# A change to a kernel

A Trainium2 kernel in raw Bass. Each change is traced through the code before it is run; then its result is given, and at the end why.

## The inputs

From the reference program:

~~~python
D_MODEL = 1024
BATCH = 1
SEQ = 512
DEPTH = 1
D_RNN = 1536
LRU_HEADS = 16
LRU_HEAD_DIM = D_RNN // LRU_HEADS
CONV_WIDTH = 4
LRU_C = 8.0
D_S5 = D_MODEL
S5_GROUP = 16
S5_GROUPS = D_S5 // S5_GROUP
S5_STATE = 64
S5_CHUNK = 128
SPLITS = (D_RNN, 2 * D_RNN, 2 * D_RNN + D_S5, 2 * D_RNN + D_S5 + D_MODEL)
D_IN = 2 * D_RNN + D_S5 + 2 * D_MODEL
N_EXPERTS = 64
TOP_K = 8
N_EXPERT_GROUPS = 8
TOPK_GROUPS = 4
D_EXPERT = 256
ROUTED_SCALE = 2.5
EXPERT_CHUNK = 8
D_PLE = 256
LN_EPS = 1e-5
ALPHA = (2 * DEPTH) ** 0.25
BETA = (8 * DEPTH) ** -0.25
kernel_name = 'hybrid_rglru_s5_moe_deepnorm'
~~~

The reference program's inputs, by name, type and shape:

~~~text
x: float32 [1, 512, 1024]
p: float32 [1, 1, 512, 256]
w_in: float32 [1, 1024, 6144]
conv_w: float32 [1, 4, 1536]
conv_b: float32 [1, 1536]
lru_wa: float32 [1, 16, 96, 96]
lru_ba: float32 [1, 16, 96]
lru_wx: float32 [1, 16, 96, 96]
lru_bx: float32 [1, 16, 96]
lru_lambda: float32 [1, 1536]
w_lru_out: float32 [1, 1536, 1024]
s5_a_re: float32 [1, 64, 64]
s5_a_im: float32 [1, 64, 64]
s5_b_re: float32 [1, 64, 64, 16]
s5_b_im: float32 [1, 64, 64, 16]
s5_c_re: float32 [1, 64, 16, 64]
s5_c_im: float32 [1, 64, 16, 64]
s5_d: float32 [1, 1024]
s5_log_dt: float32 [1, 64]
w_glu: float32 [1, 1024, 2048]
b_glu: float32 [1, 2048]
w_out: float32 [1, 1024, 1024]
ln1_g: float32 [1, 1024]
ln1_b: float32 [1, 1024]
router_w: float32 [1, 1024, 64]
router_bias: float32 [1, 64]
moe_w_gate: float32 [1, 64, 1024, 256]
moe_w_up: float32 [1, 64, 1024, 256]
moe_w_down: float32 [1, 64, 256, 1024]
shared_w_gate: float32 [1, 1024, 256]
shared_w_up: float32 [1, 1024, 256]
shared_w_down: float32 [1, 256, 1024]
ple_w: float32 [1, 256, 1024]
ple_gate_w: float32 [1, 1024, 1024]
ple_gate_b: float32 [1, 1024]
ln2_g: float32 [1, 1024]
ln2_b: float32 [1, 1024]
~~~

## The kernel

This version passes the check below. Parts that the changes do not touch are left out, as marked.

~~~python
import concourse.bass as bass
from concourse import mybir
from contextlib import ExitStack
import math
P = 128
T = 512
TT = T // P
D = 1024
KD = D // P
D_RNN = 1536
MR = D_RNN // P
NB = 4
ML = MR // NB
CB = ML * P
HD = 96
# ... lines 16 to 19 left out
NC = T // L
# ... lines 21 to 33 left out
OV = (T * K - E) // SL
NT = E + OV
LEVELS = (T - 1) // SL
NOROW = 2 * T
# ... lines 38 to 50 left out
def decoder_layer(nc, A, out):
# ... lines 52 to 59 left out
    with ctx:
        COLS = 53200
        arena = ctx.enter_context(nc.sbuf_tensor("arena", [P, COLS], f32))
        arena_at = nc.sbuf_base - 4 * COLS
        banks = [ctx.enter_context(nc.psum_tensor(f"bank{i}", [P, 512], f32)) for i in range(8)]
        def dram(name, shape, dt=f32):
            return nc.dram_tensor(name, shape, dt, kind="Internal").ap()
        u_dram = dram("u_dram", (T, D))
        k_dram = dram("k_dram", (NB, GB, GP, (2 * L - 1) * GP))
        x1_dram = dram("x1_dram", (T, D))
        acc_dram = dram("acc_dram", (T, D))
        def sem(name):
            return ctx.enter_context(nc.semaphore(name))
        top = [0]
        def at(off, cols, rows_=P):
            assert off + cols <= COLS, (off, cols)
            return arena[0:rows_, off:off + cols]
        def new(cols, rows_=P):
            off = top[0]
            top[0] += cols
            return at(off, cols, rows_)
        def part(name, off, n, width):
            assert off % 8 == 0 and off + n * width <= COLS
            t = nc.alloc_sbuf_tensor_at(name, (P, n * width), f32r, offset=arena_at + 4 * off)
            return t[:, :].rearrange("p (k t) -> p k t", k=n)
# ... lines 85 to 88 left out
        def tile_parts(name, offs):
            return [part(f"{name}{k}", o, 1, T)[:, 0] for k, o in enumerate(offs)]
        ident = new(P)
        ones = new(P)
        strict = new(P)
        chan = new(112)
        c_lru = new(2 * MR)
        lnt = new(8 * MR)
        eps_t = new(8)
        x_off = top[0]
        xT = new(KD * T).rearrange("p (k t) -> p k t", k=KD)
        late = top[0]
        xH = tile_parts("x_high", [late + k * T for k in range(KD)])
        xL = tile_parts("x_low", [x_off + k * T for k in range(KD)])
        new(KD * T)
        ylru_off = top[0]
        ylru = new(MR * T).rearrange("p (m t) -> p m t", m=MR)
        ys_off = top[0]
        ysT = new(KD * T).rearrange("p (m t) -> p m t", m=KD)
        mid = top[0]
        wa_at = [mid + m * 2 * KD * P for m in range(ML)]
        new(ML * 2 * KD * P)
# ... lines 111 to 116 stand in the diff
        rr = new(ML * T).rearrange("p (m t) -> p m t", m=ML)
        ii = new(ML * T).rearrange("p (m t) -> p m t", m=ML)
        aa = new(ML * T).rearrange("p (m t) -> p m t", m=ML)
        s5_off = top[0]
        bT = new(2 * GP * NQ).rearrange("p (c q j) -> p c q j", c=2, j=GP)
        cT = new(2 * GP * NQ).rearrange("p (c q j) -> p c q j", c=2, j=GP)
        pw = new((L + 1) * 2 * NQ).rearrange("p (j c q) -> p j c q", j=L + 1, c=2)
        misc = new(5 * NQ).rearrange("p (v q) -> p v q", v=5)
        dT = new(G, GP)
        dI = new(GB * GP, GP).rearrange("p (g j) -> p g j", g=GB)
        qc_off = top[0]
        Q = new(2 * QB * (L + 1) * GP).rearrange("p (c q j o) -> p c q j o", c=2, q=QB, j=L + 1)
        r_off = top[0]
        R = new(2 * QB * P).rearrange("p (c q x) -> p c q x", c=2, q=QB)
        uy_off = top[0]
        U2 = at(uy_off, L * GB * GP, NC).rearrange("p (l x) -> p l x", l=L)
        Y2 = U2
        new(L * GB * GP)
        Kp = at(r_off, GB * (2 * L - 1) * GP, GP).rearrange("p (g x) -> p g x", g=GB)
        rt_off = top[0]
# ... lines 137 to 142 stand in the diff
        new(2 * QB * NC + 4 * QB - 4 * NQ)
        Et = at(ys_off, NB * 2 * QB * NC).rearrange("p (b c q n) -> p b c q n", b=NB, c=2, q=QB)
        hp_off = top[0]
        hp = new(2 * QB * (NC + 1)).rearrange("p (c q n) -> p c q n", c=2, q=QB)
        mag = new(QB * NC).rearrange("p (q n) -> p q n", q=QB)
        tq = QB * (L + 1) * GP
        tmp_off = top[0]
        new(2 * tq)
        tA = at(tmp_off, tq)
        tB = at(tmp_off + tq, tq)
        t5 = [at(tmp_off + n * QB * NC, QB * NC).rearrange("p (q n) -> p q n", q=QB) for n in range(4)]
        te4 = [at(ylru_off + (ML + 2 * n) * T, NQ * NC // 2).rearrange("p (b q n) -> p b q n", b=NB, q=QB) for n in range(4)]
        wu = at(ylru_off, KD * D).rearrange("p (k c) -> p k c", k=KD)
        xtok0 = at(r_off, TT * D).rearrange("p (t d) -> p t d", t=TT)
        usb = at(rt_off, TT * D).rearrange("p (t d) -> p t d", t=TT)
        braw = at(lru_off, 2 * NS * 2 * GP, NQ).rearrange("p (c x j) -> p c x j", c=2, j=GP)
        craw = [at(o, GP * P, NQ).rearrange("p (j x) -> p j x", j=GP) for o in (lru_off + 4096, ylru_off + 8192)]
        rows = at(tmp_off, P, 112)
# ... lines 161 to 169 left out
        b0 = late + (MR + KD) * T
        b1 = b0 + WB
        m_off = b0 + 2 * WB
        merged = at(m_off, KD * T).rearrange("p (m t) -> p m t", m=KD)
        sg_off = m_off + KD * T
        sg = [[at(sg_off + (5 * n + j) * T, T) for j in range(5)] for n in range(2)]
        tail = sg_off + 10 * T
        wb_at = [mid, mid + PB, tail, tail + PB]
        wb = [at(o, MR * P).rearrange("p (k c) -> p k c", k=MR) for o in wb_at]
        wb_lo = [part(f"wb_low{n}", o, MR, P) for n, o in enumerate(wb_at)]
        wb_hi = [part(f"wb_high{n}", o + MR * P, MR, P) for n, o in enumerate(wb_at)]
        lH_off = mid + 2 * PB
        lH = tile_parts("lru_high", [lH_off + k * T for k in range(MR)])
        lL = tile_parts("lru_low", [ylru_off + k * T for k in range(MR)])
        yH = tile_parts("s5_high", [s5_off + k * T for k in range(KD - 1)] + [lH_off + MR * T])
        yL = tile_parts("s5_low", [ys_off + k * T for k in range(KD)])
        x1 = at(tail, TT * D).rearrange("p (t d) -> p t d", t=TT)
        x1T = at(late + 4096, KD * T).rearrange("p (k t) -> p k t", k=KD)
# ... lines 188 to 191 left out
        pT = at(b1 + 9216, 2 * T).rearrange("p (k t) -> p k t", k=2)
# ... lines 193 to 197 left out
        gu_raw = [plain(f"gate_up{n}", o, 2 * KD, F) for n, o in enumerate(gu_at)]
# ... lines 199 to 201 left out
        dn = [plain(f"down{n}", o, 2, D) for n, o in enumerate(dn_at)]
# ... lines 203 to 206 left out
        xe_hi = part("rows_high", tail + 4096, KD, SL)
        xe_lo = part("rows_low", tail + 4096 + KD * SL, KD, SL)
        gu_hi = [part(f"gate_up_high{n}", o, 2, w)[:, :, 0:KD * F].rearrange("p w (k f) -> p w k f", k=KD)
                 for n, (o, w) in enumerate(((x_off, KD * F), (b1 + 8192, sg_off - b1 - 8192)))]
        gu_lo = [part(f"gate_up_low{n}", o, 2 * KD, F) for n, o in enumerate(gu_at)]
        heT = [at(b1 + 10240 + 512 * n, SL) for n in range(2)]
        heT_hi = [part(f"hidden_high{n}", b1 + 10336 + 512 * n, 1, SL)[:, 0] for n in range(2)]
        heT_lo = [part(f"hidden_low{n}", b1 + 10432 + 512 * n, 1, SL)[:, 0] for n in range(2)]
        dn_hi = [part(f"down_high{n}", o, 1, D)[:, 0] for n, o in enumerate((sg_off + 4 * D, m_off))]
        dn_lo = [part(f"down_low{n}", o, 1, D)[:, 0] for n, o in enumerate(dn_at)]
# ... lines 217 to 244 left out
        texcol = sc(2719, 1)
        tilef = sc(2720, TT * K).rearrange("p (t k) -> p t k", t=TT)
        inf_ = sc(2752, TT * K).rearrange("p (t k) -> p t k", t=TT)
        place, sixteens = (sc(1744 + 64 * n, 2 * TT * K).rearrange("p (v t k) -> p v t k", v=2, t=TT) for n in range(2))
        slotD = sc(400, 2 * SL, NT)
        idxT = sc(2800, NT, SL)
        gateT = sc(2906, NT, SL)
        idxcol = sc(3012, 5, SL)
        eqt = at(b0 + 6144, TT * K * E).rearrange("p (t k e) -> p t k e", t=TT, k=K)
        eqp = at(x_off, TT * K * E).rearrange("p (t k e) -> p t k e", t=TT, k=K)
        pair = at(x_off + 2048, TT * EG * EG).rearrange("p (t a b) -> p t a b", t=TT, a=EG)
        pair2 = at(x_off + 2304, TT * EG * EG).rearrange("p (t a b) -> p t a b", t=TT, a=EG)
        in_tile = [at(x_off + t * K * NT, K * NT).rearrange("p (k n) -> p k n", k=K) for t in range(TT)]
        at_slot = [at(o, 2 * K * SL).rearrange("p (v k s) -> p v k s", v=2, k=K)
                   for o in (late, late + 2 * K * SL, sg_off, b0 + 6144)]
        s_x = [sem(f"x_tile_loaded{t}") for t in range(TT)]
        names = """ple_val wu2_loaded scaled last_ready rows_added col_seen sc_col  acc_stored slot_col  U2_turned b_val  rows_loaded s5_loaded bc_loaded wu_loaded const_ready xT_put xT_act xT_dve rows_put rows_kept
            bc_put bc_kept u_put u_kept u_stored dar_ready polar_ready
# ... lines 263 to 269 stand in the diff
            x1T_put x1T_kept pT_put pT_kept router_put score_ready mask_ready rows_zeroed
            picks_ready table_put table_kept tokT_put idx_ready ple_put pg_biased pg_sig ple_done
            sh_put sh_silu sh_hid sh_hT_put sh_hT sh_y_put sh_done texp_ready
            xT_e_put xT_e_high xT_e_low g_e_put silu_e hid_e hT_e_put hT_e_kept y_e_put y_e_act y_e_dve
             hT_e_high dn_e_high dn_e_low
             gu_e_high gu_e_low
             o_w         o_y_kept o_put o_act o_dve
            over_done out_ready out_stored""".split()
        S = {n: sem(n) for n in names}
        s_w = [sem(f"weights_loaded{n}") for n in range(4)]
        s_wgu = [sem(f"expert_in{u}") for u in range(4)]
        s_wdn = [sem(f"expert_down{u}") for u in range(4)]
        s_gath = [sem(f"rows_gathered{u}") for u in range(4)]
        def need(eng, name, v):
            if v > 0:
                eng.wait_ge(S[name], v)
        def wait(eng, s, v):
            if not isinstance(v, int) or v > 0:
                eng.wait_ge(s, v)
        block = ctx.enter_context(nc.Block())
        def bc(ap, axis, n):
            shape = list(ap.shape)
            shape.insert(axis, n)
            return ap.unsqueeze(axis).to_broadcast(shape)
        w_in, w_glu, w_lo, w_out = A["w_in"][0], A["w_glu"][0], A["w_lru_out"][0], A["w_out"][0]
        x_tok = A["x"][0].rearrange("(t p) d -> p t d", p=P)
        w_in_k = w_in.rearrange("(p k) c -> p k c", k=KD)
        w_glu_k = w_glu.rearrange("(k p) c -> p k c", p=P)
        w_lo_k = w_lo.rearrange("(k p) c -> p k c", p=P)
        X_COL, G_COL, U_COL, GA_COL, GB_COL = 0, D_RNN, 2 * D_RNN, 2 * D_RNN + D, 2 * D_RNN + 2 * D
        PIECES = []
        for h in range(CB // HD):
            r0 = h * HD
            while r0 < (h + 1) * HD:
# ... lines 304 to 312 stand in the diff
            for t in range(TT):
                sp.dma_start(xtok0[:, t, :], x_tok[:, t, :]).then_inc(s_x[t], 16)
            srcs = [(A["conv_w"][0].rearrange("w (m p) -> (w m) p", p=P), 4 * MR)]
            srcs += [(A[n][0].rearrange("(m p) -> m p", p=P), MR) for n in ("conv_b",)]
            srcs += [(A[n][0].rearrange("h j -> (h j)").rearrange("(m p) -> m p", p=P), MR) for n in ("lru_ba", "lru_bx")]
            srcs += [(A["lru_lambda"][0].rearrange("(m p) -> m p", p=P), MR)]
            srcs += [(A["b_glu"][0].rearrange("(m p) -> m p", p=P), 2 * KD)]
            r0 = 0
            for src, n in srcs:
                sp.dma_start(rows[r0:r0 + n, :], src).then_inc(S["rows_loaded"], 16)
                r0 += n
            sp.dma_start(drow, A["s5_d"][0].rearrange("(g j) -> g j", j=GP)).then_inc(S["rows_loaded"], 16)
            sp.dma_start(p_are, A["s5_a_re"][0].rearrange("(q h) n -> q (h n)", h=2)).then_inc(S["s5_loaded"], 16)
            sp.dma_start(p_aim, A["s5_a_im"][0].rearrange("(q h) n -> q (h n)", h=2)).then_inc(S["s5_loaded"], 16)
            sp.dma_start(ldt[:, 0:2], A["s5_log_dt"][0].rearrange("(q h) -> q h", h=2)).then_inc(S["s5_loaded"], 16)
            sp.dma_start(wu[:, :, 0:512], w_in_k[:, :, U_COL:U_COL + 512]).then_inc(S["wu_loaded"], 16)
            for c, n in enumerate(("s5_b_re", "s5_b_im")):
                sp.dma_start(braw[:, c].rearrange("p x j -> p (x j)"),
                             A[n][0].rearrange("(q h) n j -> q (h n j)", h=2)).then_inc(S["bc_loaded"], 16)
            for c, n in enumerate(("s5_c_re", "s5_c_im")):
# ... lines 333 to 336 left out
            def load_a(col, b, m):
                c0 = col + b * CB + m * P
                sp.dma_start(wa[m], w_in_k[:, :, c0:c0 + P]).then_inc(s_w[m], 16)
            def load_bd(b):
                for g, n in enumerate(("lru_wa", "lru_wx")):
                    for h, i0, cnt_, t, p0 in PIECES:
                        sp.dma_start(bd[p0:p0 + cnt_, g, t, h * HD:(h + 1) * HD],
                                     A[n][0, b * (CB // HD) + h, i0:i0 + cnt_, :]).then_inc(S["bd_loaded"], 16)
# ... lines 345 to 357 left out
            for b in range(NB):
# ... lines 359 to 365 left out
                sp.dma_start(k_dram[b].rearrange("g j x -> j g x"), Kp).then_inc(S["k_stored"], 16)
                sp.wait_ge(S["k_stored"], 16 * (b + 1))
                need(sp, "Y_put", 2 * b)
# ... lines 369 to 372 left out
                if b + 1 < NB:
# ... lines 374 to 376 left out
                    sp.wait_ge(S["gates_put"], 2 * ML * (b + 1))
# ... lines 378 to 380 left out
            B_SRC = ((w_in_k, GA_COL), (w_in_k, GB_COL), (w_glu_k, D), (w_glu_k, 0))
            for n in range(5 * KD):
                m, w = divmod(n, 5)
# ... lines 384 to 390 left out
                if w < 4:
                    src, c0 = B_SRC[w]
                    sp.dma_start(wb[n % 4][:, 0:KD], src[:, :, c0 + P * m:c0 + P * (m + 1)]).then_inc(s_w[n % 4], 16)
# ... lines 394 to 402 left out
            for v, n in enumerate(("ln1_g", "ln1_b", "ln2_g", "ln2_b", "ple_gate_b")):
# ... lines 404 to 408 left out
            for w, n in enumerate(("shared_w_gate", "shared_w_up")):
# ... lines 410 to 417 left out
            def load_in(e, u, done):
                for w, src in enumerate((w_gate_e, w_up_e)):
# ... lines 420 to 468 left out
        def _(pool):
# ... lines 470 to 480 left out
            nc.gpsimd.memset(bd.rearrange("p g k c -> p (g k c)"), 0.0).then_inc(S["bd_zeroed"], 1)
            def low_part(w, lo, hi, n):
                pool.wait_ge(S["w_high"], n + 1)
                nc.gpsimd.tensor_tensor(lo, w, hi.bitcast(f32), ALU.subtract).then_inc(S["w_split"], 1)
            def low_b(n):
                nk = MR if n % 5 == 4 else KD
                low_part(wb[n % 4][:, 0:nk], wb_lo[n % 4][:, 0:nk], wb_hi[n % 4][:, 0:nk], 2 * MR + n)
            for m in range(ML):
                low_part(wa[m], wa_lo[m], wa_hi[m], m)
            for b in range(NB):
                low_part(wa[0], wa_lo[0], wa_hi[0], ML * (2 * b + 1))
                pool.wait_ge(S["u2_loaded"], 16 * (b + 1))
                if b == 0:
                    pool.wait_ge(S["u_stored"], 16)
                need(pool, "Y_put", 2 * b)
                nc.gpsimd.tensor_copy(U2g.rearrange("c g (l o) -> c l g o", l=L),
                                      U2.rearrange("c l (g o) -> c l g o", g=GB)).then_inc(S["U2_turned"], 1)
                for m in range(1, ML):
                    low_part(wa[m], wa_lo[m], wa_hi[m], ML * (2 * b + 1) + m)
                pool.wait_ge(S["RT_put"], 4 * (b + 1))
                pool.wait_ge(S["U_put"], 2 * (b + 1))
                need(pool, "K_ready", b)
                nc.gpsimd.memset(Kp[:, :, 0:(L - 1) * GP], 0.0)
# ... lines 504 to 509 stand in the diff
                    low_b(0)
                for m in range(ML):
                    pool.wait_ge(S["decay_ready"], ML * b + m + 1)
                    nc.gpsimd.tensor_tensor(ii[:, m], ii[:, m], xc[:, m], ALU.mult).then_inc(S["ix_ready"], 1)
                    pool.drain()
                    nc.gpsimd.tensor_tensor(xc[:, m], aa[:, m], aa[:, m], ALU.mult).then_inc(S["square_ready"], 1)
                if b + 1 < NB:
                    for m in range(1, ML):
                        low_part(wa[m], wa_lo[m], wa_hi[m], ML * (2 * b + 2) + m)
            for n in range(1, 5 * KD):
                low_b(n)
            pool.wait_ge(S["b_val"], 5 * KD)
            nc.gpsimd.memset(ones_e, 1.0)
            nc.gpsimd.iota(iota_e, [[1, E]], base=0, channel_multiplier=0, allow_small_or_imprecise_dtypes=True)
            nc.gpsimd.iota(e128, [[SL, E]], base=0, channel_multiplier=0, allow_small_or_imprecise_dtypes=True)
            nc.gpsimd.iota(iota_s, [[1, NDMA], [NDMA, SL // NDMA]], base=0, channel_multiplier=0,
                           allow_small_or_imprecise_dtypes=True)
# ... lines 527 to 537 left out
            def gather(e, u, n):
# ... lines 539 to 541 left out
                nc.gpsimd.indirect_dma_start(
                    out=xg[u], out_offset=None, in_=x1_dram,
                    in_offset=bass.IndirectOffsetOnAxis(ap=idxcol[:, u:u + 1].bitcast(u32), axis=0),
                    bounds_check=T - 1, oob_is_err=False).then_inc(s_gath[u], 16)
            def add_rows(buf, e, n):
# ... lines 547 to 551 left out
                nc.gpsimd.indirect_dma_start(
                    out=acc_dram, out_offset=bass.IndirectOffsetOnAxis(ap=idxcol[:, 4:5].bitcast(u32), axis=0),
                    in_=yb[buf], in_offset=None, bounds_check=T - 1, oob_is_err=False,
# ... lines 555 to 593 left out
        mm = nc.tensor.matmul
        def mm3(dst, w_hi, w_lo, v_hi, v_lo, start, stop):
            mm(dst, w_hi, v_hi, start=start, stop=False)
            mm(dst, w_hi, v_lo, start=False, stop=False)
            return mm(dst, w_lo, v_hi, start=False, stop=stop)
        @block.tensor
        def _(pe):
# ... lines 601 to 617 left out
            def u_proj(n):
                hf, t = divmod(n, TT)
# ... lines 620 to 624 left out
                for k in range(KD):
                    last = mm(banks[(5 + n) % 8][:, :], xT[:, k, t * P:(t + 1) * P], wu[:, k, hf * 512:(hf + 1) * 512],
# ... lines 627 to 643 left out
            for n, v in enumerate((8, 10, 7, 3, 2)):
# ... lines 645 to 655 left out
            def b_product(v):
                m, j = divmod(v, 5)
                pe.wait_ge(S["w_split"], 2 * MR + v + 1)
                if v == 0:
                    pe.wait_ge(S["gates_kept"], 6 * NB)
                if v == 2:
                    pe.wait_ge(S["yT_kept"], 2 * NB)
                if v >= 8:
                    pm, pj = divmod(v - 8, 5)
# ... lines 665 to 668 left out
                hi, lo = wb_hi[v % 4], wb_lo[v % 4]
                nk = MR if j == 4 else KD
                for k in range(nk):
# ... lines 672 to 674 left out
                    last = mm3(banks[v % 8][:, :], hi[:, k], lo[:, k], vh, vl, k == 0, k == nk - 1)
# ... lines 676 to 680 left out
            for b in range(NB):
                for m in range(1, ML):
                    x_proj(b, m)
                def g_proj(m):
                    if m:
                        pe.wait_ge(S["conv_done"], ML * b + m)
# ... lines 687 to 692 left out
                pe.wait_ge(S["U2_turned"], b + 1)
                if b == 0:
                    pe.wait_ge(S["powers_kept"], 1)
                need(pe, "yT_kept", 2 * b)
# ... lines 697 to 702 left out
                need(pe, "Y_kept", 4 * b)
                for n in range(2 * QB):
                    q, c = divmod(n, 2)
# ... lines 706 to 709 left out
                pe.wait_ge(S["RT_kept"], 4 * (b + 1))
                for q in range(QB):
                    for c in range(2):
                        for h in range(2):
                            hs = slice(h * NS, (h + 1) * NS)
                            last = mm(banks[4 + 2 * h + q // 4][0:GP, (q % 4) * P:(q % 4 + 1) * P],
                                      bT[hs, c, b * QB + q, :], Q[hs, c, q, 0:L, :], start=(c == 0), stop=(c == 1))
                    if q % 4 == 3:
                        last.then_inc(S["K_put"], 1)
                g_proj(1)
                pe.wait_ge(S["K_ready"], b + 1)
                for c in range(2):
                    for q in range(QB):
                        for h in range(2):
                            last = mm(banks[4 + c][h * NS:(h + 1) * NS, q * NC:(q + 1) * NC],
                                      RT[:, q, c, h * NS:(h + 1) * NS], U[:, 2 * q + h, :], start=True, stop=True)
                last.then_inc(S["S_put"], 1)
# ... lines 727 to 743 stand in the diff
                    for h in range(2):
                        mm(y_bank(h, q), U[:, 2 * q + h, :], M[:, 2 * q + h, :], start=(q % 4 == 0), stop=False)
                for j in range(2):
                    for c in range(2):
                        for q in range(4 * j, 4 * j + 4):
                            for h in range(2):
                                hs = slice(h * NS, (h + 1) * NS)
                                last = mm(y_bank(h, q), hp[hs, c, q, 0:NC], Q[hs, c, q, 1:L + 1, :],
                                          start=False, stop=(c == 1 and q % 4 == 3))
                    last.then_inc(S["Y_put"], 1)
                if b + 1 < NB:
                    pe.wait_ge(S["gates_kept"], 6 * (b + 1))
                    x_proj(b + 1, 0)
                else:
                    b_product(0)
                pe.wait_ge(S["Y_kept"], 4 * (b + 1))
                for s in range(2):
# ... lines 761 to 783 left out
            for n in range(2 * TT):
                t, hf = divmod(n, 2)
                if n >= 4:
                    pe.wait_ge(S["res_added"], n - 3)
                for k in range(KD):
                    if n == 0 and k == KD - 1:
                        pe.wait_ge(S["b_done"], KD)
                    last = mm(banks[n % 4][:, :], merged[:, k, t * P:(t + 1) * P], wout[:, k, hf * 512:(hf + 1) * 512],
# ... lines 792 to 797 left out
            def ple_gate(t):
                for hf in range(2):
# ... lines 800 to 803 left out
                    for k in range(KD):
                        last = mm(banks[hf][:, :], x1T[:, k, t * P:(t + 1) * P], pleg[:, k, hf * 512:(hf + 1) * 512],
                                  start=(k == 0), stop=(k == KD - 1))
                    last.then_inc(S["ple_put"], 1)
            def ple_value(t):
# ... lines 809 to 813 left out
                for hf in range(2):
                    for k in range(2):
                        last = mm(banks[2 + hf][:, :], pT[:, k, t * P:(t + 1) * P], plew[:, k, hf * 512:(hf + 1) * 512],
# ... lines 817 to 819 left out
            def sh_in(t):
                for k in range(KD):
                    last = mm(banks[SH_BANKS[t]][:, :], x1T[:, k, t * P:(t + 1) * P], gu[3][:, k, :, :],
                              start=(k == 0), stop=(k == KD - 1))
                last.then_inc(S["sh_put"], 1)
            def route(t):
                pe.wait_ge(S["pT_kept"], 2)
                pe.wait_ge(S["x1T_kept"], 2 * t + 2)
                for k in range(KD):
                    last = mm(banks[6][:, t * E:(t + 1) * E], x1T[:, k, t * P:(t + 1) * P], wrt[:, k, :],
                              start=(k == 0), stop=(k == KD - 1))
                return last
            def ranks():
                pe.wait_ge(S["mask_ready"], 1)
                for t in range(TT):
                    for s in range(t + 1):
                        mm(banks[7][:, t * E:(t + 1) * E], strict if s == t else ones, mask[:, s, :], start=(s == 0), stop=(s == t))
                for s in range(TT):
                    last = mm(banks[7][:, TT * E:(TT + 1) * E], ones, mask[:, s, :], start=(s == 0), stop=(s == TT - 1))
                last.then_inc(S["router_put"], 1)
            def slot_table():
                for t in range(TT):
                    pe.wait_ge(S["picks_ready"], t + 1)
                    for k in range(K):
                        last = mm(banks[6][0:NT, 0:2 * SL], in_tile[t][:, k, :], at_slot[t][:, :, k, :],
                                  start=(t == 0 and k == 0), stop=(t == TT - 1 and k == K - 1))
                mm(banks[7][0:1, 400:448], texcol, ident[:, 0:48], start=True, stop=True).then_inc(S["table_put"], 1)
# ... lines 847 to 874 left out
            def sh_turn(t):
                pe.wait_ge(S["sh_hid"], t + 1)
                need(pe, "sh_hT", t - 1)
# ... lines 878 to 881 left out
            def sh_out(t):
# ... lines 883 to 885 left out
                for hf in range(2):
                    need(pe, "sh_done", 2 * (t - 1) + hf + 1)
                    for k in range(2):
                        last = mm(banks[6 + hf][:, :], hT[t % 2][:, k, :], dn[3][:, k, hf * 512:(hf + 1) * 512],
# ... lines 890 to 914 left out
            def down(i, u):
# ... lines 916 to 920 left out
                for hf in range(2):
                    hs = slice(hf * 512, (hf + 1) * 512)
                    mm3(banks[5 + hf][0:SL, :], heT_hi[u % 2], heT_lo[u % 2], dn_hi[u % 2][:, hs], dn_lo[u % 4][:, hs], True, False)
                    last = mm(banks[5 + hf][0:SL, :], heT[u % 2], dn[u % 4][:, 1, hs], start=False, stop=True)
# ... lines 925 to 955 left out
            with pe.If(n_over > 0):
                with pe.Fori(0, OV) as i:
                    with pe.If(i < n_over):
# ... lines 959 to 966 left out
                        for k in range(KD):
                            last = mm(banks[2][0:SL, :], xgT[:, k, :], gu[0][:, k, :, :], start=(k == 0), stop=(k == KD - 1))
# ... lines 969 to 975 left out
                        for hf in range(2):
                            for k in range(2):
                                last = mm(banks[5 + hf][0:SL, :], ohT[:, k, 0:SL], dn[0][:, k, hf * 512:(hf + 1) * 512],
# ... lines 979 to 982 left out
        def _(act):
            def f(out_, in_, func, **kw):
                return nc.scalar.activation(out_, in_, func, **kw)
            for t in range(TT):
                act.wait_ge(S["xT_put"], 2 * t + 1)
                f(xT[:, 0:4, t * P:(t + 1) * P], banks[2 * t][:, :].rearrange("p (k x) -> p k x", k=4),
                  ACT.Copy).then_inc(S["xT_act"], 1)
# ... lines 990 to 999 left out
            for c in (1, 3):
                act.wait_ge(S["bc_put"], c + 1)
                f((bT if c < 2 else cT)[:, 1].rearrange("p q j -> p j q"), banks[1 + c][:, :].rearrange("p (j q) -> p j q", j=GP),
                  ACT.Copy).then_inc(S["bc_kept"], 1)
            def high_a(m, n):
                act.wait_ge(s_w[m], 16 * (n + 1))
                f(wa_hi[m], wa[m], ACT.Copy).then_inc(S["w_high"], 1)
            def high_b(n):
# ... lines 1008 to 1010 left out
                f(wb_hi[n % 4][:, 0:nk], wb[n % 4][:, 0:nk], ACT.Copy).then_inc(S["w_high"], 1)
# ... lines 1012 to 1014 left out
            for k in range(KD):
                f(xH[k], xT[:, k], ACT.Copy).then_inc(S["high_ready"], 1)
            for n in range(2 * TT):
                hf, t = divmod(n, TT)
                act.wait_ge(S["u_put"], n + 1)
                f(usb[:, t, hf * 512:(hf + 1) * 512], banks[(5 + n) % 8][:, :], ACT.Copy).then_inc(S["u_kept"], 1)
            act.wait_ge(S["lru_c_ready"], 1)
            for b in range(NB):
                for m in range(ML):
                    if m == (2 if b == 0 else 0):
                        high_a(0, 2 * b + 1)
                    ch = ML * b + m
                    act.wait_ge(S["xproj_put"], ML * b + m + 1)
                    need(act, "lru_done", ML * b)
                    f(xc[:, m, :], banks[m][:, :], ACT.Identity, scale=chan[:, 3 * MR + ch:3 * MR + ch + 1],
                      bias=chan[:, 4 * MR + ch:4 * MR + ch + 1]).then_inc(S["conv_begun"], 1)
                for s in range(2):
                    act.wait_ge(S["U_put"], 2 * b + s + 1)
                    f(U[:, 8 * s:8 * s + 8, :].rearrange("p g c -> p (g c)"), banks[4 + s][:, :], ACT.Copy).then_inc(S["U_kept"], 1)
                if b == 0:
                    act.wait_ge(S["u_stored"], 16)
                for j in range(4):
                    act.wait_ge(S["RT_put"], 4 * b + j + 1)
                    f(RT[:, 2 * j:2 * j + 2].rearrange("p q c x -> p (q c x)"), banks[4 + j][:, :], ACT.Copy).then_inc(S["RT_kept"], 1)
                high_a(1, 2 * b + 1)
                high_a(2, 2 * b + 1)
                for m in range(ML):
                    act.wait_ge(S["gproj_put"], ML * b + m + 1)
                    f(ylru[:, ML * b + m, :], banks[G_BANKS[m]][:, :], ACT.Gelu_apprx_tanh).then_inc(S["g_kept"], 1)
                    for n in range(4 if m == 0 else 0):
                        j, h = divmod(n, 2)
# ... lines 1046 to 1058 stand in the diff
                    high_a(1, 2 * b + 2)
                    high_a(2, 2 * b + 2)
                else:
                    high_b(1)
                act.drain()
                for m in range(ML):
                    ch = ML * b + m
                    f(aa[:, m, :], rr[:, m, :], ACT.Exp, scale=c_lru[:, ch:ch + 1])
                    act.drain()
                    f(rr[:, m, :], rr[:, m, :], ACT.Tanh, scale=c_lru[:, MR + ch:MR + ch + 1]).then_inc(S["decay_ready"], 1)
                act.wait_ge(S["k_stored"], 16 * (b + 1))
                for n in range(4):
                    j, h = divmod(n, 2)
                    act.wait_ge(S["Y_put"], 2 * b + j + 1)
                    f(Y2.rearrange("c l (j q h o) -> c j h q l o", j=2, q=4, h=2)[:, j, h],
                      banks[4 + 2 * h + j][0:NC, :].rearrange("c (q l o) -> c q l o", q=4, l=L),
                      ACT.Gelu_apprx_tanh).then_inc(S["Y_kept"], 1)
                for m in range(ML):
                    act.wait_ge(S["mult2_ready"], ML * b + m + 1)
                    f(rr[:, m, :], rr[:, m, :], ACT.Sqrt).then_inc(S["mult_ready"], 1)
                for s in range(2):
                    act.wait_ge(S["yT_put"], 2 * b + s + 1)
                    f(ysT[:, 2 * b + s, :].rearrange("p (c l) -> p l c", l=L),
                      banks[4 + s][:, :].rearrange("p (l c) -> p l c", l=L), ACT.Copy).then_inc(S["yT_kept"], 1)
            act.drain()
            for k in range(KD):
                if k == KD - 1:
                    act.wait_ge(S["lru_done"], MR)
                f(yH[k], ysT[:, k], ACT.Copy).then_inc(S["high_ready"], 1)
# ... lines 1088 to 1090 left out
            for k in range(MR):
                f(lH[k], ylru[:, k], ACT.Copy).then_inc(S["high_ready"], 1)
                if k == 3:
                    high_b(4)
            for n in range(5 * KD):
                m, j = divmod(n, 5)
                if j == 0:
                    need(act, "b_done", m - 1)
                if j < 3:
                    act.wait_ge(S["b_val"], n + 1)
                    kw = {"bias": chan[:, 8 * MR + KD + m:8 * MR + KD + m + 1]} if j == 2 else {}
                    f(sg[m % 2][j], banks[n % 8][:, :], ACT.Sigmoid, **kw).then_inc(S["b_sig"], 1)
                if 0 < n < 5 * KD - 4:
                    high_b(n + 4)
            def x1_kept(t, halves):
                act.wait_ge(S["x1T_put"], t + 1)
                for h in halves:
                    f(x1T[:, 4 * h:4 * h + 4, t * P:(t + 1) * P], banks[4 + h][:, :].rearrange("p (k x) -> p k x", k=4),
                      ACT.Copy).then_inc(S["x1T_kept"], 1)
            for t in range(TT):
                act.wait_ge(S["var_ready"], t + 1)
                f(stats[:, 4 * t + 2:4 * t + 3], stats[:, 4 * t + 1:4 * t + 2], ACT.Sqrt, bias=eps_t[:, 0:1]).then_inc(S["std_ready"], 1)
                if t == 2:
                    act.wait_ge(S["pT_put"], 1)
                    for c in range(2):
                        f(pT[:, c, :], banks[6 + c][:, :], ACT.Copy).then_inc(S["pT_kept"], 1)
# ... lines 1117 to 1120 left out
            f(score.rearrange("p t e -> p (t e)"), banks[6][:, 0:TT * E], ACT.Sigmoid).then_inc(S["score_ready"], 1)
            for t in range(TT):
                act.wait_ge(S["pg_biased"], 2 * t + 2)
                f(tmpd[t % 2], tmpd[t % 2], ACT.Sigmoid).then_inc(S["pg_sig"], 1)
            def rows_high(i, u):
                act.wait_ge(S["xT_e_put"], 4 * i + u + 1)
                for h in range(2):
                    f(xe_hi[:, 4 * h:4 * h + 4], banks[h][:, 0:4 * SL].rearrange("p (k x) -> p k x", k=4),
                      ACT.Copy).then_inc(S["xT_e_high"], 1)
            def gate_up_high(i, u):
                act.wait_ge(s_wgu[u % 4], 32 * i + 32 * (u // 4 + 1))
                wait(act, S["g_e_put"], 4 * i + u - 1)
                for k in range(2):
                    for w in range(2):
                        ks = slice(KD * w + 4 * k, KD * w + 4 * k + 4)
                        f(gu_hi[u % 2][:, w, 4 * k:4 * k + 4], gu_raw[u % 4][:, ks], ACT.Copy).then_inc(S["gu_e_high"], 1)
            def down_high(i, u):
# ... lines 1138 to 1141 left out
                f(dn_hi[u % 2], dn[u % 4][:, 0], ACT.Copy).then_inc(S["dn_e_high"], 1)
            def hid_high(i, u):
                act.wait_ge(S["hT_e_put"], 4 * i + u + 1)
                f(heT_hi[u % 2], banks[4][:, 0:SL], ACT.Copy).then_inc(S["hT_e_high"], 1)
            def y_kept(i, u):
                wait(act, S["rows_added"], 64 * i + 16 * (u - 1))
                act.wait_ge(S["y_e_put"], 4 * i + u + 1)
                f(yb[u % 2][:, 0:512], banks[5][0:SL, :], ACT.Copy).then_inc(S["y_e_act"], 1)
# ... lines 1150 to 1161 left out
            def sh_silu(t):
                act.wait_ge(S["sh_put"], t + 1)
                need(act, "sh_hid", t - 1)
# ... lines 1165 to 1183 left out
            with act.If(n_over > 0):
                with act.Fori(0, OV) as i:
                    with act.If(i < n_over):
                        act.wait_ge(S["o_put"], 4 * i + 1)
                        f(xgT[:, 0:4, :], banks[0][:, 0:4 * SL].rearrange("p (k x) -> p k x", k=4), ACT.Copy).then_inc(S["o_act"], 1)
# ... lines 1189 to 1191 left out
            for t in range(TT):
                act.wait_ge(S["var_ready"], TT + t + 1)
                f(stats[:, 4 * t + 2:4 * t + 3], stats[:, 4 * t + 1:4 * t + 2], ACT.Sqrt, bias=eps_t[:, 0:1]).then_inc(S["std_ready"], 1)
        @block.vector
        def _(dve):
# ... lines 1197 to 1232 left out
            V_.tensor_copy(chan, banks[0][:, 0:112])
            V_.tensor_copy(dT, banks[0][0:GP, P:P + G])
            d()
            lam = chan[:, 7 * MR:8 * MR]
# ... lines 1237 to 1284 left out
            tt(sm[:, 10, :], sm[:, 10, :], sm[:, 11, :], ALU.subtract)
# ... lines 1286 to 1288 left out
            for _ in range(3):
# ... lines 1290 to 1293 left out
                tt(cos, sm[:, 0, :], sm[:, 1, :], ALU.subtract)
                ts(sin, sm[:, 4, :], 2.0, None, ALU.mult)
                d()
            for n in (1, 2, 4):
# ... lines 1298 to 1301 left out
                for c, (f0, f1, op) in enumerate(((cr, ci, ALU.subtract), (ci, cr, ALU.add))):
# ... lines 1303 to 1308 left out
            def low(dst, v, hi, n):
                dve.wait_ge(S["high_ready"], n + 1)
                tt(dst, v, hi.bitcast(f32), ALU.subtract).then_inc(S["low_ready"], 1)
# ... lines 1312 to 1325 left out
            tt(bT[:, 0], w[0], w[1], ALU.subtract)
            tt(bT[:, 1], w[2], w[3], ALU.add)
            d()
            def tables_in(b):
                qs = slice(b * QB, (b + 1) * QB)
                need(dve, "k_stored", 16 * b)
# ... lines 1332 to 1337 left out
                for c, (c0, c1, op) in enumerate(((0, 1, ALU.subtract), (1, 0, ALU.add))):
                    tt(x8, bb[0], pv[c0], ALU.mult)
# ... lines 1340 to 1344 left out
            def tables_out(b):
                qs = slice(b * QB, (b + 1) * QB)
                x, y = (tm.rearrange("p (q j o) -> p q j o", q=QB, j=L + 1) for tm in (tA, tB))
                need(dve, "Y_put", 2 * b)
                cc = [bc(cT[:, c, qs, :], 2, L + 1) for c in range(2)]
                pv = [bc(pw[:, 0:L + 1, k, qs].rearrange("p j q -> p q j"), 3, GP) for k in range(2)]
                for c in range(2):
# ... lines 1352 to 1354 left out
                    if c == 0:
                        tt(Q[:, 0], x, y, ALU.subtract)
                    else:
                        stt(Q[:, 1].rearrange("p q j o -> p (q j o)"), tA, -1.0, tB, ALU.mult, ALU.subtract)
                    d()
                dve.sem_inc(S["Q_ready"], 1)
            def turns():
# ... lines 1362 to 1367 left out
                while n < NC:
# ... lines 1369 to 1378 left out
                    tt(Et[:, :, 0, :, n:2 * n], a0, a1, ALU.subtract)
                    tt(Et[:, :, 1, :, n:2 * n], a2, a3, ALU.add)
                    if 2 * n < NC:
# ... lines 1382 to 1384 left out
                        tt(V[:, 0], V[:, 0], V[:, 3], ALU.subtract)
# ... lines 1386 to 1399 left out
            for b in range(NB):
                for m in range(ML):
                    ch = ML * b + m
                    dve.wait_ge(S["conv_begun"], ch + 1)
                    for s in range(1, 4):
                        wc = (3 - s) * MR + ch
                        ins = stt(xc[:, m, s:], banks[m][:, 0:T - s], chan[:, wc:wc + 1], xc[:, m, s:], ALU.mult, ALU.add)
                        if s < 3:
                            d()
                    ins.then_inc(S["conv_done"], 1)
# ... lines 1410 to 1412 left out
                dve.wait_ge(S["S_put"], b + 1)
# ... lines 1414 to 1422 left out
                tt(a2, a2, a3, ALU.subtract)
# ... lines 1424 to 1428 left out
                hr, hi = hp[:, 0, :, 1:NC + 1], hp[:, 1, :, 1:NC + 1]
# ... lines 1430 to 1432 left out
                tt(hr, a0, a2, ALU.subtract)
# ... lines 1434 to 1437 left out
                tt(hi, a0, a2, ALU.add).then_inc(S["h_ready"], 1)
# ... lines 1439 to 1441 left out
                for m in range(ML):
                    ch = ML * b + m
                    dve.wait_ge(S["square_ready"], ch + 1)
                    stt(rr[:, m], xc[:, m], 1.0, rr[:, m], ALU.add, ALU.mult).then_inc(S["mult2_ready"], 1)
                for m in range(ML):
                    ch = ML * b + m
                    dve.wait_ge(S["mult_ready"], ch + 1)
                    dve.wait_ge(S["ix_ready"], ch + 1)
                    V_.memset(rr[:, m, 0:1], 1.0)
                    d()
                    tt(ii[:, m], ii[:, m], rr[:, m], ALU.mult)
                    d()
                    V_.tensor_tensor_scan(rr[:, m], aa[:, m], ii[:, m], 0.0, ALU.mult, ALU.add)
                    d()
                    dve.wait_ge(S["g_kept"], ch + 1)
                    tt(ylru[:, ch], ylru[:, ch], rr[:, m], ALU.mult).then_inc(S["lru_done"], 1)
# ... lines 1458 to 1465 left out
            for m in range(KD):
# ... lines 1467 to 1469 left out
                stt(s[3], banks[(5 * m + 3) % 8][:, :], chan[:, 8 * MR + m:8 * MR + m + 1], s[2], ALU.add, ALU.mult)
# ... lines 1471 to 1482 left out
            def scale(v, t, gb, n):
# ... lines 1484 to 1486 left out
                ts(v, v, stats[:, 4 * t:4 * t + 1], stats[:, 4 * t + 3:4 * t + 4], ALU.subtract, ALU.mult)
# ... lines 1488 to 1504 left out
            V_.tensor_copy(x1T[:, 4:8, (TT - 1) * P:T], banks[5][:, :].rearrange("p (k x) -> p k x", k=4)).then_inc(S["x1T_kept"], 1)
# ... lines 1506 to 1598 left out
            tt(cbase, ovi, ovc, ALU.subtract)
# ... lines 1600 to 1604 left out
            tt(cbase, cbase, e128, ALU.subtract)
# ... lines 1606 to 1659 left out
            def sh_hid(t):
                dve.wait_ge(S["sh_silu"], t + 1)
                need(dve, "sh_hT_put", t - 1)
# ... lines 1663 to 1672 left out
            def rows_low(i, u):
                for h in range(2):
                    ks = slice(4 * h, 4 * h + 4)
                    dve.wait_ge(S["xT_e_high"], 8 * i + 2 * u + h + 1)
                    tt(xe_lo[:, ks], banks[h][:, 0:4 * SL].rearrange("p (k x) -> p k x", k=4), xe_hi[:, ks].bitcast(f32),
                       ALU.subtract).then_inc(S["xT_e_low"], 1)
            def gate_up_low(i, u):
                for k in range(2):
                    for w in range(2):
                        ks = slice(KD * w + 4 * k, KD * w + 4 * k + 4)
                        dve.wait_ge(S["gu_e_high"], 16 * i + 4 * u + 2 * k + w + 1)
                        tt(gu_lo[u % 4][:, ks], gu_raw[u % 4][:, ks], gu_hi[u % 2][:, w, 4 * k:4 * k + 4].bitcast(f32),
                           ALU.subtract).then_inc(S["gu_e_low"], 1)
# ... lines 1686 to 1689 left out
            def expert(i, u, more=True):
# ... lines 1691 to 1698 left out
                tt(dn_lo[u % 4], dn[u % 4][:, 0], dn_hi[u % 2].bitcast(f32), ALU.subtract).then_inc(S["dn_e_low"], 1)
# ... lines 1700 to 1704 left out
                tt(heT_lo[u % 2], banks[4][:, 0:SL], heT_hi[u % 2].bitcast(f32), ALU.subtract).then_inc(S["hT_e_kept"], 1)
# ... lines 1706 to 1754 left out
def kernel(**inputs):
# ... lines 1756 to 1764 left out
    out = nc.dram_tensor("out_dram", (1, T, D), mybir.dt.float32, kind="ExternalOutput").ap()
# ... lines 1766 to 1768 left out
~~~

## The check

Each version is built for the chip and then run in the instruction-level simulator with its race detector on. The run must end, and the outputs must be finite and agree with the reference within bounds. A version can fail by a data race, a semaphore race, a deadlock, NaN or inf, wrong values, a read of memory that it has not written, or a refusal by the build. The simulator fills memory that was never written with NaN and refuses most reads of bytes that still belong to an earlier tile.

## Change 1, to the kernel above

~~~diff
--- before.py
+++ after.py
@@ -111,6 +111,7 @@
         wa = [at(o, KD * P).rearrange("p (k c) -> p k c", k=KD) for o in wa_at]
         wa_lo = [part(f"wa_low{n}", o, KD, P) for n, o in enumerate(wa_at)]
         wa_hi = [part(f"wa_high{n}", o + KD * P, KD, P) for n, o in enumerate(wa_at)]
+        bd_off = top[0]
         bd = new(2 * ML * CB).rearrange("p (g k c) -> p g k c", g=2, k=ML)
         lru_off = top[0]
         xc = new(ML * T).rearrange("p (m t) -> p m t", m=ML)
@@ -137,6 +138,14 @@
         RT = new(2 * QB * P).rearrange("p (q c x) -> p q c x", q=QB, c=2)
         U2g = at(top[0], GB * P, NC).rearrange("p (g x) -> p g x", g=GB)
         M = new(GB * P).rearrange("p (g x) -> p g x", g=GB)
+        bd_hi_a = part("bd_high_a", uy_off + 1792, 2, P)
+        bd_hi_b = part("bd_high_b", rt_off + ML * T, 4, P)
+        bd_hi = [[bd_hi_a[:, 0], bd_hi_b[:, 0], bd_hi_a[:, 1]], [bd_hi_b[:, 1 + m] for m in range(ML)]]
+        bd_sq = [at(bd_off + g * ML * CB, ML * 512).rearrange("p (k x) -> p k x", k=ML)[:, :, 0:P] for g in range(2)]
+        bd_sq_lo = [part(f"bd_low{g}", bd_off + g * ML * CB, ML, 512)[:, :, 0:P] for g in range(2)]
+        bd_lo = [[bd_sq_lo[g][:, m] for m in range(ML)] for g in range(2)]
+        xc_hi = tile_parts("conv_high", [rt_off + m * T for m in range(ML)])
+        xc_lo = tile_parts("conv_low", [uy_off + m * T for m in range(ML)])
         u_off = top[0]
         U = new(GB * NC).rearrange("p (g c) -> p g c", g=GB)
         V = new(4 * NQ).rearrange("p (c b q) -> p c b q", c=4, b=NB)
@@ -263,7 +272,7 @@
             powers_ready powers_put powers_kept lru_c_ready
             high_ready low_ready w_high w_split K_kept u2_loaded bd_loaded bd_zeroed U_put U_kept xproj_put conv_begun conv_done
             R_ready RT_put RT_kept gproj_put g_kept Q_ready K_put K_ready k_stored M_loaded S_put h_ready
-            gates_put gates_kept decay_ready square_ready ix_ready mult2_ready mult_ready lru_done
+            bd_high bd_low xc_high xc_low gates_put gates_kept decay_ready square_ready ix_ready mult2_ready mult_ready lru_done
             Y_put Y_kept yT_put yT_kept
             b_sig b_done wout_loaded lnp_loaded pleg_loaded
             ple_loaded shared_loaded res_put res_added var_ready std_ready x1_ready x1_stored
@@ -304,9 +313,9 @@
                 n = min((h + 1) * HD, (r0 // P + 1) * P) - r0
                 PIECES.append((h, r0 - h * HD, n, r0 // P, r0 % P))
                 r0 += n
-        PAIRS = [(k, m) for m in range(ML) for k in range(ML)
-                 if any(t == k and h * HD < (m + 1) * P and (h + 1) * HD > m * P for h, _, _, t, _ in PIECES)]
-        LRU_BANKS = [2, 3, 0, 1, 2, 3]
+        GATES = [(0, 0), (0, 2), (1, 0), (1, 2), (0, 1), (1, 1)]
+        GATE_BANK = {(0, 0): 2, (0, 2): 0, (1, 0): 3, (1, 2): 1, (0, 1): 2, (1, 1): 0}
+        SIDES = {0: (1, 0, 64, 96, 32), 2: (1, 64, 64, 0, 32), 1: (0, 96, 32, 0, 64), 3: (2, 0, 32, 64, 64)}
         G_BANKS = [3, 0, 1]
         @block.sync
         def _(sp):
@@ -504,6 +513,19 @@
                 nc.gpsimd.tensor_tensor(dI, bc(ident[0:GP, 0:GP], 1, GB), bc(dT[:, b * GB:(b + 1) * GB], 2, GP), ALU.mult)
                 pool.drain()
                 pool.sem_inc(S["K_kept"], 1)
+                def conv_low(n, k):
+                    pool.wait_ge(S["xc_high"], ML * b + n + 1)
+                    nc.gpsimd.tensor_tensor(xc_lo[k], xc[:, k], xc_hi[k].bitcast(f32), ALU.subtract).then_inc(S["xc_low"], 1)
+                def square_low(n, w, lo, hi):
+                    pool.wait_ge(S["bd_high"], 3 * b + n + 1)
+                    nc.gpsimd.tensor_tensor(lo, w, hi.bitcast(f32), ALU.subtract).then_inc(S["bd_low"], 1)
+                pool.wait_ge(S["k_stored"], 16 * (b + 1))
+                conv_low(0, 0)
+                conv_low(1, 2)
+                square_low(0, bd_sq[0][:, 0:ML:2], bd_sq_lo[0][:, 0:ML:2], bd_hi_a)
+                conv_low(2, 1)
+                square_low(1, bd_sq[0][:, 1], bd_sq_lo[0][:, 1], bd_hi_b[:, 0])
+                square_low(2, bd_sq[1], bd_sq_lo[1], bd_hi_b[:, 1:1 + ML])
                 if b + 1 < NB:
                     low_part(wa[0], wa_lo[0], wa_hi[0], ML * (2 * b + 2))
                 else:
@@ -727,17 +749,41 @@
                 g_proj(2)
                 pe.wait_ge(S["bd_loaded"], 16 * 2 * len(PIECES) * (b + 1))
                 pe.wait_ge(S["conv_done"], ML * (b + 1))
-                for n in range(2 * ML):
-                    g, m = divmod(n, ML)
-                    if n in (1, 2, 3):
-                        pe.wait_ge(S["g_kept"], ML * b + n)
-                    if n > 3:
-                        pe.wait_ge(S["gates_kept"], 6 * b + n - 3)
-                    ks = [k for k, mt in PAIRS if mt == m]
-                    for k in ks:
-                        last = mm(banks[LRU_BANKS[n]][:, :], bd[:, g, k, m * P:(m + 1) * P], xc[:, k, :],
-                                  start=(k == ks[0]), stop=(k == ks[-1]))
-                    last.then_inc(S["gates_put"], 1)
+                def gate_square(g, m, part):
+                    w, v = ((bd_hi, xc_hi), (bd_hi, xc_lo), (bd_lo, xc_hi))[part]
+                    return mm(banks[GATE_BANK[g, m]][:, :], w[g][m], v[m], start=(part == 0), stop=(part == 2))
+                def gate_side(g, m, side):
+                    k, r0, nr, c0, ncol = SIDES[side]
+                    mm(banks[GATE_BANK[g, m]][c0:c0 + ncol, :],
+                       bd[r0:r0 + nr, g, k, m * P + c0:m * P + c0 + ncol], xc[r0:r0 + nr, k, :],
+                       start=False, stop=False)
+                for g in range(2):
+                    if g == 0:
+                        pe.wait_ge(S["g_kept"], ML * b + 2)
+                    else:
+                        pe.wait_ge(S["g_kept"], ML * b + 3)
+                    for m in (0, 2):
+                        if g == 0:
+                            pe.wait_ge(S["xc_low"], ML * b + (1 if m == 0 else 2))
+                        else:
+                            pe.wait_ge(S["bd_high"], 3 * b + 3)
+                        gate_square(g, m, 0)
+                        gate_square(g, m, 1)
+                    gate_side(g, 0, 0)
+                    gate_side(g, 2, 2)
+                    pe.wait_ge(S["bd_low"], 3 * b + (1 if g == 0 else 3))
+                    for m in (0, 2):
+                        gate_square(g, m, 2).then_inc(S["gates_put"], 1)
+                pe.wait_ge(S["gates_kept"], 6 * b + 2)
+                pe.wait_ge(S["xc_low"], ML * (b + 1))
+                for g in range(2):
+                    gate_square(g, 1, 0)
+                    gate_square(g, 1, 1)
+                for g in range(2):
+                    gate_side(g, 1, 1)
+                    gate_side(g, 1, 3)
+                for g in range(2):
+                    gate_square(g, 1, 2).then_inc(S["gates_put"], 1)
                 pe.wait_ge(S["h_ready"], b + 1)
                 pe.wait_ge(S["M_loaded"], 16 * L * (b + 1))
                 for q in range(QB):
@@ -1046,13 +1092,22 @@
                         act.wait_ge(S["K_put"], 2 * b + j + 1)
                         f(Kp.rearrange("p (j q h) x -> p j q h x", q=4, h=2)[:, j, :, h, (L - 1) * GP:],
                           banks[4 + 2 * h + j][0:GP, :].rearrange("p (q x) -> p q x", q=4), ACT.Copy).then_inc(S["K_kept"], 1)
+                    if m == 1:
+                        act.wait_ge(S["bd_loaded"], 16 * 2 * len(PIECES) * (b + 1))
+                        act.wait_ge(S["U2_turned"], b + 1)
+                        f(bd_hi_a, bd_sq[0][:, 0:ML:2], ACT.Copy).then_inc(S["bd_high"], 1)
+                        act.wait_ge(S["conv_done"], ML * (b + 1))
+                        act.wait_ge(S["S_put"], b + 1)
+                        for k in (0, 2, 1):
+                            f(xc_hi[k], xc[:, k], ACT.Copy).then_inc(S["xc_high"], 1)
+                        f(bd_hi_b[:, 0], bd_sq[0][:, 1], ACT.Copy).then_inc(S["bd_high"], 1)
+                        f(bd_hi_b[:, 1:1 + ML], bd_sq[1], ACT.Copy).then_inc(S["bd_high"], 1)
                 if b + 1 < NB:
                     high_a(0, 2 * b + 2)
-                for n in range(2 * ML):
-                    g, m = divmod(n, ML)
+                for n, (g, m) in enumerate(GATES):
                     ch = (5 + g) * MR + ML * b + m
                     act.wait_ge(S["gates_put"], 6 * b + n + 1)
-                    f((rr, ii)[g][:, m, :], banks[LRU_BANKS[n]][:, :], ACT.Sigmoid, bias=chan[:, ch:ch + 1]).then_inc(S["gates_kept"], 1)
+                    f((rr, ii)[g][:, m, :], banks[GATE_BANK[g, m]][:, :], ACT.Sigmoid, bias=chan[:, ch:ch + 1]).then_inc(S["gates_kept"], 1)
                     if n == 3 and b + 1 == NB:
                         high_b(0)
                 if b + 1 < NB:
~~~

### Trace

1. The diff, hunk by hunk.
   - Buffers: `bd_off`; `bd_sq`; f32r aliases `bd_hi_a`/`bd_hi_b`, `bd_sq_lo`, `xc_hi` over RT, `xc_lo` over U2.
   - Semaphores: `bd_high bd_low xc_high xc_low`.
   - Tables: `GATES`, `GATE_BANK`, `SIDES` replace `PAIRS`, `LRU_BANKS`.
   - GpSimd: three `conv_low` and three `square_low` per block, behind `k_stored`.
   - PE: each gate is a three-product f32r square plus fp32 side pieces; banks 0 to 3.
   - ScalarE: high-part copies inside `m == 1`; sigmoids in `GATES` order.

2. Does the decomposition cover the block-diagonal weight? CB = 384, HD = 96. PIECES are head 0 rows 0-95 (tile 0); head 1 rows 96-127 of tile 0 and 0-63 of tile 1; head 2 rows 64-127 of tile 1 and 0-31 of tile 2; head 3 rows 32-127 of tile 2. Output tile 0 needs, off its square, tile 1 rows 0-63 into columns 96-127: `(1, 0, 64, 96, 32)`. Tile 2 needs tile 1 rows 64-127 into 0-31: `(1, 64, 64, 0, 32)`. Tile 1 needs tile 0 rows 96-127 into 0-63 and tile 2 rows 0-31 into 64-127: `SIDES[1]` and `SIDES[3]`. All four match.

3. Do the square views address the right bytes? Stride 512 is one tile row of 384 plus 128, so index k gives `bd[:, g, k, k*128:(k+1)*128]`. For g = 1 the view spans 1152 to 2688, past bd's 2304, but the slice `0:P` ends at 1152 + 1024 + 128 = 2304. Nothing of xc is touched.

4. The low parts are written over bd itself. Do the zeros off the diagonal survive the single memset? Zero minus its high part is zero, so they do, and each next load rewrites every piece. The side reads use columns outside the squares, so they still see fp32 weights. The load for b+1 follows `sp.wait_ge(S["gates_put"], 2 * ML * (b + 1))`; PE had waited for `bd_low` 3b+3 by then, so GpSimd's writes and ScalarE's reads are complete.

5. What lies under the aliases? From the shapes, U2 is 2048 columns and L*GB*GP = 8*256. R is 2048 columns, and Kp is 16*15*16 = 3840 from `r_off`, ending at uy_off + 1792. `bd_hi_a` takes uy_off + 1792 to 2048, just past Kp, and overlaps only U2. ScalarE waits `U2_turned` b+1 first. `xc_lo` takes uy_off 0 to 1536, overlapping both Kp and U2. GpSimd waits `k_stored` 16(b+1), so the store has read Kp.

6. `xc_hi` takes rt_off 0 to 1536 and `bd_hi_b` 1536 to 2048; RT is exactly 2048 wide, and M starts after it. RT's reader is the S product. ScalarE waits `S_put` b+1 before the first `xc_hi` copy, and `bd_hi_b` comes later. The next RT write waits `RT_put`, issued by PE after these gates. Y2 overwrites the uy region only after `Y_put`, also after the gates. GpSimd's reads of the high parts are covered because PE waited `bd_low` 3b+3 and `xc_low` 3(b+1).

7. Counts, b = 0: ScalarE gives bd_high 1, xc_high 1, 2, 3 for k = 0, 2, 1, then bd_high 2, 3. GpSimd waits xc_high 1 and 2 with k = 0 and 2, bd_high 1, xc_high 3 with k = 1, bd_high 2, bd_high 3. Each names the buffer it reads. For b = 3 the bases are 9, and the last values 12. Each semaphore has one incrementing engine.

8. PE for g = 0, m = 0 waits only `xc_low` 3b+1, yet reads `bd_hi_a`, which has `bd_high`. Is that read unordered? `xc_low` 3b+1 follows `xc_high` 3b+1, whose copy stands on ScalarE after the `bd_hi_a` copy. The Trainium skill states ScalarE's queue is strict FIFO; that the earlier write has landed is less explicitly stated. Two further waits, `conv_done` and `S_put`, stand between the copies. This is the thinnest ordering, but there is a path. Later reads of `bd_hi_b` wait `bd_high` 3b+3, and the low products wait `bd_low` 1 or 3 as needed; `bd_low[0][1]` falls under the 3.

9. Banks. G_BANKS gives 3, 0, 1; xproj uses 0, 1, 2. Before g = 0 PE has `g_kept` 3b+2 (banks 3 and 0 free) and `conv_done` 3b+3 (bank 2 free): banks 2 and 0 are legal. Before g = 1 `g_kept` 3b+3 frees bank 1. The last two gates reuse 2 and 0 after `gates_kept` 6b+2; the first two in GATES are (0,0) in bank 2 and (0,2) in bank 0. PE's increments come (0,0), (0,2), (1,0), (1,2), (0,1), (1,1), the same order ScalarE reads.

10. Accumulation: the square with `start=True` writes all 128 partitions and 512 columns, so every bit is set; sides add with start False, and the third product stops. No second group shares an open bank. Are the sides legal? Starts are 0, 64, 96 for rows and 0, 64, 96 for columns, which the Trainium skill allows at 0/32/64/96. Sides 1 and 3 are different row tiles in one bank, but their outputs are partitions 0-63 and 64-127; the skill reports different quadrants clean. The builder's handling of a start at 96 is not printed.

11. Deadlock? ScalarE at m = 1 waits `S_put`, which needs RT, U and `K_ready`; ScalarE's share of those is issued earlier, at m = 0 or before. `g_kept` 3b+2 is already given, and m = 2 follows once `g_proj(2)` runs. GpSimd's new waits stand before `low_part` for the next wa[0], whose high part ScalarE issues after its m loop. The `bd_loaded` for b+1 needs only gates_put 6(b+1). No cycle appears; the hidden waits in the load lines cannot be read.

12. Later writes to xc: ScalarE raises `decay_ready` after all six sigmoids, so GpSimd's square overwrites xc after every side has read it. GpSimd operands are all SBUF. No column is added to the arena.

13. Weighing: nothing found fails on every schedule. The riskiest new access is PE's first read of `bd_hi_a`, closed by the chain through `xc_low` and `xc_high` to ScalarE's FIFO order; next is the side matmul at start 96. The forecast is a pass.

Verdict before the run: it passes the check (chance of passing: 75 in 100).

### Result

The version read memory that it had not written, or went out of bounds.

~~~text
RuntimeError: Attempt to read data for sbuf tensor arena (id: 6) accessed memory that's potentially conflicting with
  - bd_low0_73 (line 83, 
~~~

## Trying a fix

The message, cut after "line 83,", says that a read through `arena` met bytes possibly still held by `bd_low0_73`. `bd_sq_lo` places that tensor over `bd`, and `square_low` writes whole 128 by 128 squares through it. `load_bd` rewrites only the head pieces: in tile 0, rows 0-95 of columns 96-127 are outside them. Step 4 checks that those zeros keep their value, not who owns them. In block 1 `bd_sq` reads them through `arena`. If a strided write claims its whole span, block 0's reads conflict already. The low parts need bytes that `arena` fully rewrites before reading. `aa` supplies 1536 columns: its last readers precede `lru_done`, and `Exp` rewrites it after all six `gates_put`. The squares need 768, without new columns or waits.

~~~diff
--- before.py
+++ after.py
@@ -143,5 +143,5 @@
         bd_hi = [[bd_hi_a[:, 0], bd_hi_b[:, 0], bd_hi_a[:, 1]], [bd_hi_b[:, 1 + m] for m in range(ML)]]
         bd_sq = [at(bd_off + g * ML * CB, ML * 512).rearrange("p (k x) -> p k x", k=ML)[:, :, 0:P] for g in range(2)]
-        bd_sq_lo = [part(f"bd_low{g}", bd_off + g * ML * CB, ML, 512)[:, :, 0:P] for g in range(2)]
+        bd_sq_lo = [part(f"bd_low{g}", s5_off - ML * T + g * ML * P, ML, P) for g in range(2)]
         bd_lo = [[bd_sq_lo[g][:, m] for m in range(ML)] for g in range(2)]
         xc_hi = tile_parts("conv_high", [rt_off + m * T for m in range(ML)])
~~~

`bd` now stays with `arena`, so square and side reads meet no low tensor. ScalarE's wait on `lru_done` precedes its `xc_high` increments, which GpSimd awaits before writing into `aa`; `Exp` follows every gate product. The risks are a left-out alias of `aa`, and ownership of `xc_lo` and `bd_hi_a`, whose upper 64 partitions the 64-row `U2` does not rewrite. `U2` does not read those partitions either, so a pass is more likely than not. Chance of passing: 72 in 100.

The patched version passed the check.

The run confirms that moving the low parts to `aa` clears the refusal and that the forecast's risks, a left-out alias of `aa` and the upper 64 partitions of `xc_lo` and `bd_hi_a`, did not stop it. It does not tell whether block 0 or block 1 was refused first, and the patched version was not run on a chip. The patch removes the refused read without a new wait: the low parts are no longer written in place over `bd`, and the rest of the change stays. By the printed code the values are the same with and without it. The calls of `load_bd` stand in left-out lines.

## Why change 1 failed

The rule comes from the check: it "refuses most reads of bytes that still belong to an earlier tile". Before the change the memset, the loads and the gate reads all went through `arena`, so the corners that no piece covers never changed owner. By the code only the checker objects: those corners hold zero minus zero. No chip run shows it (not run).

The trace in hindsight. Step 4 stopped short, though its words hold for the values: "Zero minus its high part is zero, so they do, and each next load rewrites every piece." It settled the value of the corners without asking under which name those bytes were last written. By contrast, in-place `wa_lo` is followed by a load of all of `wa[m]`. Step 13 then named PE's first read of `bd_hi_a` as the riskiest new access and forecast a pass, which proved false, because the `arena` read of `bd` after the writes through `bd_sq_lo` was never weighed.

Step 10 also misuses the Trainium skill's PSUM page: its clean different-quadrant runs pair two different engines. For two TensorE writes the page quotes AWS that different row tiles cannot access one bank at the same time, with the measured error for the same quadrant. `gate_side(g, 1, 1)` and `gate_side(g, 1, 3)` share a bank on disjoint quadrants; the patched version keeps them, and its pass in the simulator does not settle them for a chip.

Step 5 is also wrong that `bd_hi_a` "overlaps only U2": `xtok0`, 4096 columns from `r_off`, covers those bytes too. It is loaded once, ahead of the loop over blocks, and is not the tensor that the message names.

To carry over. When bytes are written under a second tensor name, check that every byte a later read covers under another name has been rewritten under that name since; a load by pieces leaves the gaps owned by the other tile even where their value is right.
